# Transformer layer with paged latent attention, pooling branch and convolutional gated FFN

A Trainium2 kernel in raw Bass, and a series of changes to it. Each change is traced through the code, then its result is given.

The kernel streams most weight slabs by DMA into two `raw` buffers; in the FFN, as in most groups, the scalar engine copies each into `w_hi` and the vector engine writes the remainder to `w_lo`, so that the tensor engine multiplies float32 data as float32r high and low halves. The FFN runs 11 chunks of 12 slabs each. In every chunk, eight up slabs fill `ps` banks 0 to 3 and four down slabs (`d` from 0 to 3) each fill four banks, alternating between 4 to 7 and 0 to 3. The scalar and vector engines turn the up results into `hid_hi` and `hid_lo`, and the vector engine adds each down output to a tile of `x1`. Counting semaphores order the engines: `hi_ready`, `lo_ready` and `slab_used` for the slabs, `dn_done` for the first three outputs of each down slab (the fourth raises `slab_used`), and `dn_taken` for those already read from `ps`.

## The inputs

The reference program's inputs, by name, type and shape:

~~~text
x_prompt: float32 [1, 256, 2048]
x_sample: float32 [8, 8, 2048]
cache_kv_latent: float32 [1, 80, 128, 512]
cache_k_rope: float32 [1, 80, 128, 64]
page_table: int32 [8, 8]
state_pool: float32 [1, 8, 15, 1024]
state_conv: float32 [1, 8, 2, 5632]
norm_attn_g: float32 [1, 2048]
w_in: float32 [1, 2048, 8768]
b_gates: float32 [1, 2, 2048]
kv_norm_g: float32 [1, 512]
w_uk: float32 [1, 512, 16, 128]
w_uv: float32 [1, 512, 16, 128]
w_attn_out: float32 [1, 2048, 2048]
w_pool_group: float32 [1, 4, 256, 256]
pool_scale: float32 [1, 1024]
w_pool_out: float32 [1, 1024, 2048]
w_o: float32 [1, 2048, 2048]
norm_ffn_g: float32 [1, 2048]
w_up: float32 [1, 2048, 11264]
conv_w: float32 [1, 3, 5632]
conv_b: float32 [1, 5632]
w_down: float32 [1, 5632, 2048]
norm_final_g: float32 [2048]
~~~

## The kernel

This version passes the check below. Parts that the changes do not touch are left out, as marked.

~~~python
from contextlib import ExitStack
import concourse.bass as bass
from concourse import mybir
F32 = mybir.dt.float32
F32R = mybir.dt.float32r
I32 = mybir.dt.int32
ACT = mybir.ActivationFunctionType
ALU = mybir.AluOpType
AX = mybir.AxisListType
P = 128
D, NP, NB, NT = 2048, 256, 8, 8
NS = NB * NT
T = NP + NS
KD = D // P
H, DN, DR, DV, R = 16, 128, 64, 128, 512
RT = R // P
PAST, PAGE = 1024, 128
NPG = PAST // PAGE
PW, BUF = 1024, 15
PT_ = PW // P
FF, CW = 5632, 3
FT = FF // P
SCALE = float(DN + DR) ** -0.5
EPS = 1e-6
NEG = -1e30
SLAB = 16 * P
PSEG, SSEG = BUF + NP, BUF + NT
PEXT = PSEG + NB * SSEG
CPS, CSS = CW - 1 + NP, CW - 1 + NT
CEXT = CPS + NB * CSS
FPC = 4
NCH = FT // FPC
ORDER = [("ckv", 4), ("pool", 8), ("q_rope", 8), ("krope_group", 2), ("gate_b", 16), ("pool_out", 8),
# ... lines 34 to 36 left out
NSLAB = 0
# ... lines 38 to 40 left out
GS = G0["sample"]
NDENSE = NSLAB - 2 * NB
QUAD = NPG // 2
TCOL = R + DR
def dense_index(g):
    return g if g < GS else g - 2 * NB
def split_index(g):
    return g - (4 if g > G0["ukt"] else 0) - (4 if g > G0["uv2"] else 0)
def raw_index(g):
    return dense_index(g) - (2 if g >= G0["ukt"] + 4 else 0) - (2 if g >= G0["uv2"] + 4 else 0)
NWHOLE = G0["ffn"] - split_index(G0["ffn"])
VEC = {}
NVEC = 0
# ... lines 54 to 57 left out
CST = {}
NCST = 0
# ... lines 60 to 63 left out
def program(nc, slabs, x, vecs, consts, cache_t, cache, pages, pool_hist, conv_hist,
# ... lines 65 to 67 left out
    def region(nbytes):
        at = place[0]
        place[0] += nbytes + (-nbytes) % 64
        assert place[0] <= nc.sbuf_usable_end, place
        return at
    def sb(name, shape, dt=F32, at=None):
        n = 4
        for d in shape[1:]:
            n *= d
        return nc.alloc_sbuf_tensor_at(name, shape, dt, offset=region(n) if at is None else at)
    with ExitStack() as ctx:
        def sem(name):
            return ctx.enter_context(nc.semaphore(name))
# ... lines 81 to 99 left out
        TB = KD * T * 4
# ... lines 101 to 153 left out
        qr_s = sb("qr_s", [DR, NB, NT, H], at=left)
        h2_hi = sb("h2_hi", [P, KD, T], F32R, at=r1)
        h2_lo = sb("h2_lo", [P, KD, T], F32R, at=r1 + TB)
        hid_hi = sb("hid_hi", [P, FPC, T], F32R, at=a_reg)
        hid_lo = sb("hid_lo", [P, FPC, T], F32R, at=a_reg + FPC * T * 4)
        aext = sb("aext", [P, 2, CEXT], at=a_reg + 2 * FPC * T * 4)
        cv = sb("cv", [P, 3, CEXT], at=a_reg + 13312)
        silu = sb("silu", [P, 2, CEXT], at=b_reg)
        hid32 = sb("hid32", [P, 2, T], at=b_reg + 4096)
        chist = sb("chist", [P, FT, NB, CW - 1], at=b_reg + 8192)
        cstate = sb("cstate", [P, FT, 1 + NB, CW - 1], at=b_reg + 12288)
        ps = ctx.enter_context(nc.psum_tensor("ps", [P, 8, 512], F32))
        def col(name, i):
            return vec[:, VEC[name] + i:VEC[name] + i + 1]
        def const(name, n=None):
            return cst[:, CST[name]:CST[name] + n]
        ident, ones = const("ident", P), const("ones", P)
        x_in = [sem(f"x_in{i}") for i in range(4)]
        vec_in, hist_in, again_in, chist_in = (sem(n) for n in ("vec_in", "hist_in", "again_in", "chist_in"))
        acc_step = [sem(f"acc_step{i}") for i in range(4)]
        raw_full = [sem("raw_full0"), sem("raw_full1")]
        hi_ready, lo_ready = sem("hi_ready"), sem("lo_ready")
        slab_used, slab_taken = sem("slab_used"), sem("slab_taken")
        sq_done, sum_done, norm, h_32, h_hi_r, h_lo_r = ([sem(f"{n}{i}") for i in range(4)] for n in
                                                         ("sq_done", "sum_done", "norm", "h_32", "h_hi_r", "h_lo_r"))
        u_zero, u_hist, st_done = sem("u_zero"), sem("u_hist"), sem("st_done")
        pool_step, pooled_r, pool_hi, pool_lo = (sem(n) for n in ("pool_step", "pooled_r", "pool_hi", "pool_lo"))
        op_32, op_hi_r, op_lo_r = sem("op_32"), sem("op_hi_r"), sem("op_lo_r")
        kr_copied, kr_step, kr_ready = sem("kr_copied"), sem("kr_step"), sem("kr_ready")
        qr_copied, qr_step, qr_ready = sem("qr_copied"), sem("qr_step"), sem("qr_ready")
        sc_done, sc_masked, mx_done, ex_done, rc_done, pn_done, pt_done, pt_taken, pv_done, ohi_done, olo_done = (
            sem("p_" + n) for n in ("sc_done", "sc_masked", "mx_done", "ex_done", "rc_done", "pn_done", "pt_done",
                                    "pt_taken", "pv_done", "ohi_done", "olo_done"))
        qrs_ready, cn_done, cn_taken = sem("qrs_ready"), sem("cn_done"), sem("cn_taken")
        t_full = [sem("t_full0"), sem("t_full1")]
        c_full, c_used = [sem("c_full0"), sem("c_full1")], sem("c_used")
        (ss_done, sn_done, sx_step, sx_done, sr_step, spn_done, spt_done, spt_act, spt_dve, spv_done, sl_done,
         ql_hi_r, ql_lo_r) = (
            sem("s_" + n) for n in ("ss_done", "sn_done", "sx_step", "sx_done", "sr_step", "spn_done", "spt_done",
                                    "spt_act", "spt_dve", "spv_done", "sl_done", "ql_hi_r", "ql_lo_r"))
        om_hi = sem("om_hi")
        whole_full = [sem("whole_full0"), sem("whole_full1")]
        mg_step, mg_32, mg_hi, mg_lo = sem("mg_step"), sem("mg_32"), sem("mg_hi"), sem("mg_lo")
        ah_ready, a_ready, cv_step, silu_r, hd_32, hd_hi, hd_lo = (
            sem("f_" + n) for n in ("ah_ready", "a_ready", "cv_step", "silu_r", "hd_32",
                                    "hd_hi", "hd_lo"))
        a_zero, cs_done, dn_done, dn_taken = sem("f_a_zero"), sem("f_cs_done"), sem("f_dn_done"), sem("f_dn_taken")
        y_step, out_sem = sem("y_step"), sem("out_sem")
        def page_halves(w, q):
            return (w[q][:, :].rearrange("p (a c) -> p a c", a=QUAD),
                    t_raw[q][:, :].rearrange("p (a c) -> p a c", a=QUAD)[:, :, 0:R])
        block = ctx.enter_context(nc.Block())
        @block.sync
        def _(sp):
            for c in range(4):
                sp.dma_start(xT[:, 4 * c:4 * c + 4, :], x[:, 4 * c:4 * c + 4, :]).then_inc(x_in[c], 16)
            sp.dma_start(raw[0], slabs[0]).then_inc(raw_full[0], 16)
            sp.dma_start(vec[:, :], vecs).then_inc(vec_in, 16)
            sp.dma_start(cst[:, :], consts).then_inc(vec_in, 16)
            sp.dma_start(page_sb[:, :], pages).then_inc(vec_in, 16)
            sp.dma_start(raw[1], slabs[1]).then_inc(raw_full[1], 16)
            sp.dma_start(hist[:, :, :], pool_hist).then_inc(hist_in, 16)
            def stream(g0, g1):
                d0 = dense_index(g0)
                with sp.Fori(d0 // 2, (d0 + g1 - g0) // 2) as i:
                    for s in range(2):
                        sp.wait_ge(lo_ready, i * 2 + (split_index(g0) - d0 + s - 1))
                        sp.dma_start(raw[s], slabs[i * 2 + s]).then_inc(raw_full[s], 16)
            stream(2, G0["ukt"])
            def pages_of(b, q):
                first = b * NPG + q * QUAD
                return nc.values_load_multi_w_load_instructions(
                    page_sb[0:1, first:first + QUAD], engines=(mybir.EngineType.SP,), min_val=0, max_val=n_phys - 1)[1]
            def whole_slabs(name, free):
                for q in range(2):
                    sp.wait_ge(slab_used, free + q + 1)
                    sp.dma_start(whole[2 + q], slabs[dense_index(G0[name] + 2 + q)]).then_inc(whole_full[q], 16)
            def into_raw(g):
                sp.dma_start(raw[g % 2], slabs[dense_index(g)]).then_inc(raw_full[g % 2], 16)
            def by_latent(b, q):
                pages4 = pages_of(b, q)
                for j in range(QUAD):
                    sp.dma_start(t_raw[q][:, j * TCOL:(j + 1) * TCOL],
                                 cache_t[bass.ds(pages4[j], 1)].rearrange("a p c -> (a p) c")).then_inc(t_full[q], 16)
            def by_token(b, q):
                if b:
                    sp.wait_ge(c_used, 2 * (b - 1) + q + 1)
                else:
                    sp.wait_ge(slab_used, G0["ukt"])
                pages4 = pages_of(b, q)
                for j in range(QUAD):
                    sp.dma_start(c_raw[q][:, j * R:(j + 1) * R],
                                 cache[bass.ds(pages4[j], 1)].rearrange("a p c -> (a p) c")).then_inc(c_full[q], 16)
            for q in range(2):
                sp.wait_ge(lo_ready, G0["ukt"] + q - 1)
                into_raw(G0["ukt"] + q)
            whole_slabs("ukt", G0["ukt"] - 2)
# ... lines 251 to 280 left out
        def _(pool):
            def halves_lo(n, lo, src, hi):
                for k in range(KD):
                    pool.wait_ge(h_hi_r[n], k + 1)
                    nc.gpsimd.tensor_tensor(lo[:, k, :], src[:, k, :], hi[:, k, :], ALU.subtract).then_inc(h_lo_r[n], 1)
# ... lines 286 to 303 left out
            for odd in range(2):
                pool.wait_ge(u_hist, 3) if odd == 0 else pool.wait_ge(qrs_ready, 1)
                for j in range(8):
                    last = nc.gpsimd.tensor_copy(qr_s[:, :, :, 2 * j + odd], qr[64 * odd:64 * odd + 64, j, NP:T]
# ... lines 308 to 320 left out
            def history(f, s):
                nc.gpsimd.tensor_copy(sa[s][:, :, 0:CW - 1], chist[:, bass.ds(f, 1), :, :].rearrange(
                    "p a b t -> p (a b) t")).then_inc(ah_ready, 1)
            def state(f, s):
                nc.gpsimd.tensor_copy(cstate[:, bass.ds(f, 1), 0, :], aext[:, s:s + 1, NP:CPS]).then_inc(cs_done, 1)
                nc.gpsimd.tensor_copy(cstate[:, bass.ds(f, 1), 1:, :].rearrange("p a b t -> p (a b) t"),
                                      sa[s][:, :, NT:CSS]).then_inc(cs_done, 1)
# ... lines 328 to 339 left out
        def _(act):
            def copy(out, in_):
                return nc.scalar.activation(out, in_, ACT.Copy)
            def split(g):
                if 0 <= g - GS < 2 * NB:
                    act.wait_ge(t_full[g % 2], 64 * ((g - GS) // 2 + 1))
                    copy(*page_halves(w_hi, g % 2)).then_inc(hi_ready, 1)
                else:
                    act.wait_ge(raw_full[g % 2], 16 * (raw_index(g) // 2 + 1))
                    copy(w_hi[g % 2][:, :], raw[g % 2]).then_inc(hi_ready, 1)
            def steps(name, take, last=False):
                g0 = G0[name]
                n = dict(ORDER)[name]
                with act.Fori(0, n // 2) as i:
                    for s in range(2):
                        act.wait_ge(slab_used, i * 2 + (g0 + s + 1))
                        act.wait_ge(raw_full[s], i * 16 + 16 * (raw_index(g0 + 2) // 2 + 1))
                        copy(w_hi[s][:, :], raw[s]).then_inc(hi_ready, 1)
                        take(i, s)
            def split_after(g):
                act.wait_ge(slab_used, g + 1)
                split(g + 2)
            def square(n, src, k):
                nc.scalar.activation(sq[:, k, :], src[:, k, :], ACT.Square).then_inc(sq_done[n], 1)
            def root(n):
                act.wait_ge(norm[n], 1)
                nc.scalar.activation(rstd[:, :], nv[:, :], ACT.Sqrt).then_inc(norm[n], 1)
            def halves_hi(n, out, src, tiles):
                for k in range(tiles):
                    act.wait_ge(h_32[n], k + 1)
                    copy(out[:, k, :], src[:, k, :]).then_inc(h_hi_r[n], 1)
# ... lines 371 to 402 left out
            def gate(buf, bias):
                def take(i, s):
                    k = i * 2 + s
                    nc.scalar.activation(buf[:, bass.ds(k, 1), :].rearrange("p a t -> p (a t)"), ps[:, s, 0:T],
                                         ACT.Sigmoid, bias=vec[:, bass.ds(i * 2 + (s + VEC[bias]), 1)]
                                         ).then_inc(slab_taken, 1)
                return take
            def take_rope(i, s):
                j = i * 2 + s
                act.wait_ge(qr_ready, i * 2 + (s + 1))
                copy(qr[:, bass.ds(j, 1), :].rearrange("p a t -> p (a t)"), ps[:, s, 0:T])
                for q in range(4):
                    last = copy(qsw[32 * q:32 * q + 32, s, :], ps[32 * (q ^ 1):32 * (q ^ 1) + 32, s, 0:T])
                last.then_inc(slab_taken, 1)
# ... lines 417 to 461 left out
            for i in range(H + 3):
                if i < H:
                    act.wait_ge(mx_done, 2 * (i + 1))
                    for q in range(2):
                        c0, c1 = (0, P) if q == 0 else (P, 3 * P)
                        nc.scalar.activation(sm[:, i % 3, c0:c1], sm[:, i % 3, c0:c1], ACT.Exp,
                                             bias=nmx[:, 2 * i + q:2 * i + q + 1],
# ... lines 469 to 494 left out
            def query_hi(b):
                copy(ql_hi[:, b % 2, :], qlat[:, b, :, :].rearrange("p j c -> p (j c)")).then_inc(ql_hi_r, 1)
# ... lines 497 to 529 left out
            def take_merged(i, s):
                act.wait_ge(mg_32, i * 2 + (s + 1))
                copy(m_hi[:, bass.ds(i * 2 + s, 1), :].rearrange("p a t -> p (a t)"), m32[:, s, :]).then_inc(mg_hi, 1)
# ... lines 533 to 535 left out
            def take_o(i, s):
                k = i * 2 + s
                act.wait_ge(slab_taken, i * 2 + (G0["w_o"] + s + 1))
                nc.scalar.activation(sq[:, bass.ds(k, 1), :], x1[:, bass.ds(k, 1), :], ACT.Square).then_inc(sq_done[2], 1)
# ... lines 540 to 545 left out
            def chunk(c, last_chunk):
                for l in range(12):
# ... lines 548 to 557 left out
                    if last_chunk and l >= 8:
                        for k in range(4 * (l - 8), 4 * (l - 8) + 4):
                            act.wait_ge(dn_taken, 16 * NCH + k + 1)
                            square(3, x1, k)
                    if l < 8 and not s:
                        act.wait_ge(ah_ready, c * FPC + (f + 1))
                        bank = 2 * (f % 2)
                        copy(aext[:, f % 2, CW - 1:CPS], ps[:, bank, 0:NP])
                        copy(aext[:, f % 2, CPS:].rearrange("p (b t) -> p b t", b=NB)[:, :, CW - 1:],
                             ps[:, bank, NP:T].rearrange("p (b t) -> p b t", b=NB)).then_inc(a_ready, 1)
                        act.wait_ge(cv_step, c * 3 * FPC + 3 * (f + 1))
                        nc.scalar.activation(silu[:, f % 2, CW - 1:], cv[:, 2, CW - 1:], ACT.Silu,
# ... lines 570 to 575 left out
        def _(dve):
            def tt(out, a, b, op):
                return nc.vector.tensor_tensor(out, a, b, op)
            def lo_of(s):
                tt(w_lo[s][:, :], raw[s], w_hi[s][:, :], ALU.subtract).then_inc(lo_ready, 1)
            def split(g):
                dve.wait_ge(hi_ready, split_index(g) + 1)
                if 0 <= g - GS < 2 * NB:
                    for f in range(2):
                        nc.vector.tensor_copy(k_rope[g % 2][:, :, f * DR:f * DR + DR],
                                              t_raw[g % 2][f * DR:f * DR + DR, :].rearrange(
                                                  "p (a c) -> p a c", a=QUAD)[:, :, R:])
                    out, src = page_halves(w_lo, g % 2)
                    tt(out, src, page_halves(w_hi, g % 2)[0], ALU.subtract).then_inc(lo_ready, 1)
                else:
                    lo_of(g % 2)
            def acc_start(n):
                nc.vector.memset(na[:, :], 0.0).then_inc(acc_step[n], 1)
            def acc_add(n, k):
                dve.wait_ge(sq_done[n], k + 1)
                dve.wait_ge(acc_step[n], k + 1)
                tile = sq[:, k, :] if isinstance(k, int) else sq[:, bass.ds(k, 1), :].rearrange("p a t -> p (a t)")
                tt(na[:, :], na[:, :], tile, ALU.add).then_inc(acc_step[n], 1)
            def steps(name, take):
                g0 = G0[name]
                with dve.Fori(0, dict(ORDER)[name] // 2) as i:
                    for s in range(2):
                        dve.wait_ge(hi_ready, i * 2 + (split_index(g0 + 1) + s + 2))
                        lo_of(s)
                        take(i, s)
# ... lines 606 to 620 left out
            def normed(n, out, src, gain, tiles, done):
                for k in range(tiles):
                    nc.vector.scalar_tensor_tensor(out=out[:, k, :], in0=src[:, k, :], scalar=col(gain, k),
                                                   in1=rstd[:, :], op0=ALU.mult, op1=ALU.mult).then_inc(done, 1)
            def halves_lo(n, lo, src, hi, tiles):
                for k in range(tiles):
                    dve.wait_ge(h_hi_r[n], k + 1)
                    tt(lo[:, k, :], src[:, k, :], hi[:, k, :], ALU.subtract).then_inc(h_lo_r[n], 1)
# ... lines 629 to 674 left out
            def pool_low(j):
                dve.wait_ge(pool_hi, j + 1)
                tt(p_lo[:, 2 * j:2 * j + 2, :], pl[:, j % 2, :, :], p_hi[:, 2 * j:2 * j + 2, :], ALU.subtract
                   ).then_inc(pool_lo, 1)
# ... lines 679 to 702 left out
            def take_rope(i, s):
                dve.wait_ge(slab_taken, i * 2 + (G0["q_rope"] + s + 1))
                t = qr[:, bass.ds(i * 2 + s, 1), :].rearrange("p a t -> p (a t)")
                tt(t, t, const("cos", T), ALU.mult).then_inc(qr_step, 1)
                tt(qsw[:, s, :], qsw[:, s, :], const("sin", T), ALU.mult).then_inc(qr_step, 1)
                dve.wait_ge(qr_step, i * 4 + 2 * (s + 1))
                tt(t, t, qsw[:, s, :], ALU.add).then_inc(qr_ready, 1)
# ... lines 710 to 725 left out
            def take_pool_out(i, s):
                dve.wait_ge(slab_used, i * 2 + (G0["pool_out"] + s + 1))
                for j in range(2):
                    g = gate_b[:, bass.ds(i * 4 + (2 * s + j), 1), :].rearrange("p a t -> p (a t)")
                    last = tt(g, ps[:, s + 2 * j, 0:T], g, ALU.mult)
                last.then_inc(slab_taken, 1)
# ... lines 732 to 736 left out
            for i in range(H + 4):
                if i < H:
# ... lines 739 to 745 left out
                    for q in range(2):
                        c0, c1 = (0, P) if q == 0 else (P, 3 * P)
                        nc.vector.tensor_reduce(nmx[:, 2 * i + q:2 * i + q + 1], sm[:, i % 3, c0:c1], AX.X, ALU.max,
                                                negate=True).then_inc(mx_done, 1)
                if 1 <= i < H + 1:
# ... lines 751 to 754 left out
                    for q in range(2):
                        c0, c1 = (0, P) if q == 0 else (P, 3 * P)
                        nc.vector.tensor_scalar(sm[:, h % 3, c0:c1], sm[:, h % 3, c0:c1],
                                                rinv[:, 2 * h + q:2 * h + q + 1], None, ALU.mult).then_inc(pn_done, 1)
# ... lines 759 to 794 left out
                tt(o_lo[:, 4 * j:4 * j + 4, NP:T], ps[:, g % 2, 0:4 * NS].rearrange("p (h t) -> p h t", h=4),
                   o_hi[:, 4 * j:4 * j + 4, NP:T], ALU.subtract).then_inc(slab_taken, 1)
                if j >= 2:
                    split(G0["attn_out"] + j - 2)
            def take_merged(i, s):
                k = i * 2 + s
                dve.wait_ge(slab_used, i * 2 + (G0["attn_out"] + s + 1))
                tt(mt[:, s, :], ps[:, s, 0:T], gate_a[:, bass.ds(k, 1), :].rearrange("p a t -> p (a t)"), ALU.mult
                   ).then_inc(slab_taken, 1)
                dve.wait_ge(slab_taken, i * 2 + (G0["attn_out"] + s + 1))
                tt(m32[:, s, :], mt[:, s, :], gate_b[:, bass.ds(k, 1), :].rearrange("p a t -> p (a t)"), ALU.add
                   ).then_inc(mg_32, 1)
                dve.wait_ge(mg_hi, i * 2 + (s + 1))
                tt(m_lo[:, bass.ds(k, 1), :].rearrange("p a t -> p (a t)"), m32[:, s, :],
                   m_hi[:, bass.ds(k, 1), :].rearrange("p a t -> p (a t)"), ALU.subtract).then_inc(mg_lo, 1)
            steps("attn_out", take_merged)
            dve.wait_ge(again_in, 16)
            def take_o(i, s):
                k = i * 2 + s
                dve.wait_ge(slab_used, i * 2 + (G0["w_o"] + s + 1))
                tt(x1[:, bass.ds(k, 1), :].rearrange("p a t -> p (a t)"), ps[:, s, 0:T],
                   x_again[:, bass.ds(k, 1), :].rearrange("p a t -> p (a t)"), ALU.add).then_inc(slab_taken, 1)
                acc_add(2, k)
            acc_start(2)
            steps("w_o", take_o)
            rsqrt(2, D)
            normed(2, sq, x1, "g_ffn", KD, h_32[2])
            nc.vector.memset(nmx[:, 1:2], 0.0).then_inc(dn_taken, 16)
            def chunk(c, last_chunk):
                for l in range(12):
                    s = l % 2
                    f = l // 2
                    g = c * 12 + (G0["ffn"] + l)
                    if l < 8 and s:
                        vb = 2 * (f % 2) + 1
                        dve.wait_ge(slab_used, g + 1)
                        dve.wait_ge(silu_r, c * FPC + (f + 1))
                        nc.vector.tensor_tensor(hid32[:, f % 2, 0:NP], ps[:, vb, 0:NP], silu[:, f % 2, CW - 1:CPS],
                                                ALU.mult)
                        tt(hid32[:, f % 2, NP:T].rearrange("p (b t) -> p b t", b=NB),
                           ps[:, vb, NP:T].rearrange("p (b t) -> p b t", b=NB),
                           silu[:, f % 2, CPS:].rearrange("p (b t) -> p b t", b=NB)[:, :, CW - 1:],
                           ALU.mult).then_inc(hd_32, 1)
                        dve.wait_ge(hd_32, c * FPC + (f + 1))
                        dve.wait_ge(hd_hi, c * FPC + (f + 1))
                        tt(hid_lo[:, f, :], hid32[:, f % 2, :], hid_hi[:, f, :], ALU.subtract).then_inc(hd_lo, 1)
                    if l >= 8:
                        for n in range(4):
                            bank = 4 * (1 - s) + n
                            k = 4 * (l - 8) + n
                            if n < 3:
                                dve.wait_ge(dn_done, c * 12 + (3 * (l - 8) + n + 1))
                            else:
                                dve.wait_ge(slab_used, g + 1)
                            tt(x1[:, k, :], ps[:, bank, 0:T], x1[:, k, :], ALU.add).then_inc(dn_taken, 1)
                        if last_chunk:
                            for k in range(4 * (l - 8), 4 * (l - 8) + 4):
                                acc_add(3, k)
                    if not (last_chunk and l >= 10):
                        dve.wait_ge(hi_ready, g + (3 - NWHOLE))
                        lo_of(s)
                    if l < 8 and not s:
                        dve.wait_ge(a_ready, c * FPC + (f + 1))
                        dve.wait_ge(ah_ready, c * FPC + (f + 1))
                        a = aext[:, f % 2, :]
                        for j in range(CW):
                            w = vec[:, bass.ds(c * FPC + (VEC["conv_w"] + j * FT + f), 1)]
                            src = a[:, j:CEXT - (CW - 1 - j)]
                            dst = cv[:, j, CW - 1:]
                            if j == 0:
                                nc.vector.tensor_scalar(dst, src, w, None, ALU.mult).then_inc(cv_step, 1)
                            else:
                                dve.wait_ge(cv_step, c * 3 * FPC + (3 * f + j))
                                nc.vector.scalar_tensor_tensor(out=dst, in0=src, scalar=w, in1=cv[:, j - 1, CW - 1:],
                                                               op0=ALU.mult, op1=ALU.add).then_inc(cv_step, 1)
            with dve.Fori(0, NCH - 1) as c:
                chunk(c, False)
            acc_start(3)
            chunk(NCH - 1, True)
            rsqrt(3, D)
            for k in range(KD):
                nc.vector.scalar_tensor_tensor(out=x1[:, k, :], in0=x1[:, k, :], scalar=col("g_fin", k),
                                               in1=rstd[:, :], op0=ALU.mult, op1=ALU.mult).then_inc(y_step, 1)
        @block.tensor
        def _(pe):
            def mm(out, a, b, start, stop, **kw):
                return nc.tensor.matmul(out, a, b, start=start, stop=stop, **kw)
            def blk(w, n, m=1):
                return w[:, n * P:(n + m) * P]
            def slab(s, g, outs, per_out=False, before=None, free=True, whole_before=0):
                pe.wait_ge(hi_ready, g + (1 - whole_before))
                if free:
                    pe.wait_ge(slab_taken, g - 1)
                if per_out:
                    pe.wait_ge(lo_ready, g + (1 - whole_before))
                def high(out, terms):
                    for k, (w, hi, lo) in enumerate(terms):
                        if before is not None:
                            before(k)
                        mm(out, w(w_hi[s]), hi, k == 0, False)
                        mm(out, w(w_hi[s]), lo, False, False)
                def low(out, terms):
                    for k, (w, hi, lo) in enumerate(terms):
                        last = mm(out, w(w_lo[s]), hi, False, k == len(terms) - 1)
                    return last
                if per_out:
                    for out, terms in outs:
                        high(out, terms)
                        last = low(out, terms)
                else:
                    for out, terms in outs:
                        high(out, terms)
                    pe.wait_ge(lo_ready, g + (1 - whole_before))
                    for out, terms in outs:
                        last = low(out, terms)
                last.then_inc(slab_used, 1)
            def wb(n, m=1):
                return lambda w: blk(w, n, m)
            def dense(s, hi, lo):
                return [(ps[:, s, 0:T], [(wb(k), hi[:, k, :], lo[:, k, :]) for k in range(KD)])]
            def group(name, outs_of, before=None, **kw):
                g0 = G0[name]
                kw["whole_before"] = g0 - split_index(g0)
                if before is not None:
                    slab(0, g0, outs_of(0), before=before, **kw)
                    slab(1, g0 + 1, outs_of(1), **kw)
                with pe.Fori(0 if before is None else 1, dict(ORDER)[name] // 2) as i:
                    for s in range(2):
                        slab(s, i * 2 + (g0 + s), outs_of(s), **kw)
            def sum_squares(n, tiles):
                pe.wait_ge(acc_step[n], tiles + 1)
                mm(ps[:, 7, 0:T], ones, na[:, :], True, True).then_inc(sum_done[n], 1)
            pe.wait_ge(vec_in, 48)
            sum_squares(0, KD)
            def wait_h(n):
                def before(k):
                    pe.wait_ge(h_hi_r[n], k + 1)
                    pe.wait_ge(h_lo_r[n], k + 1)
                return before
            slab(0, 0, dense(0, h_hi, h_lo), before=wait_h(0), free=False)
            slab(1, 1, dense(1, h_hi, h_lo), free=False)
# ... lines 936 to 1017 left out
            for b in range(NB):
                if b < 4:
                    pe.wait_ge(olo_done, H)
                else:
                    pe.wait_ge(cn_taken, b - 3)
                for r in range(RT):
# ... lines 1024 to 1027 left out
            def slab_ready(g, j, nth):
                if j < 2:
                    pe.wait_ge(raw_full[j], 16 * (raw_index(g) // 2 + 1))
                else:
                    pe.wait_ge(whole_full[j % 2], 16 * nth)
                pe.wait_ge(slab_taken, g - 1)
# ... lines 1034 to 1062 left out
            def values(b, q):
                pe.wait_ge(c_full[q], 64 * (b + 1))
                for a in range(QUAD):
                    pg = q * QUAD + a
                    for r in range(RT):
                        last = mm(ps[:, 6, r * P:r * P + P], c_raw[q][:, a * R + r * P:a * R + r * P + P],
                                  spt[:, pg * P:pg * P + P], pg == 0 and r == 0, False, skip_group_check=True)
                last.then_inc(c_used, 1)
# ... lines 1071 to 1080 left out
                                            sp_[:, pg * P:pg * P + P], ident)
                    nc.tensor.transpose(ps[0:NT, 7, P:2 * P], sp_[:, PAST:PAST + NT], ident).then_inc(spt_done, 1)
                if i < NB:
                    score(i, 1)
                    out = ps[:, 7, 0:NT]
                    if i:
                        pe.wait_ge(spt_act, i)
                    t0 = NP + NT * i
                    for r in range(RT):
                        mm(out, qlat[:, i, r, :], c32[:, r, t0:t0 + NT], r == 0, False)
                    mm(out, qr_s[0:DR, i, :, :].rearrange("p t h -> p (t h)"), kr[0:DR, t0:t0 + NT], False, True
                       ).then_inc(ss_done, 1)
                if i:
                    pe.wait_ge(spt_act, b + 1)
                    pe.wait_ge(spt_dve, b + 1)
                    if b:
                        pe.wait_ge(sl_done, b)
                    values(b, 0)
                    values(b, 1)
                    for r in range(RT):
                        last = mm(ps[:, 6, r * P:r * P + P], cnew[:, b, r * P:r * P + P], sptn[:, :], False,
                                  r == RT - 1, skip_group_check=True)
                    last.then_inc(spv_done, 1)
            pe.wait_ge(sl_done, NB)
            for j in range(4):
                g = G0["uv2"] + j
                slab_ready(g, j, 2)
                for hh in range(4):
                    for r in range(RT):
                        last = mm(ps[:, g % 2, hh * NS:(hh + 1) * NS].rearrange("p (b t) -> p b t", b=NB),
                                  blk(whole[j], 4 * r + hh), ola[:, :, r, (4 * j + hh) * NT:(4 * j + hh + 1) * NT],
                                  r == 0, r == RT - 1)
                last.then_inc(slab_used, 1)
            group("attn_out", lambda s: dense(s, o_hi, o_lo),
                  before=lambda k: pe.wait_ge(slab_taken, G0["uv2"] + k // 4 + 1))
            group("w_o", lambda s: dense(s, m_hi, m_lo), before=lambda k: pe.wait_ge(mg_lo, k + 1))
            sum_squares(2, KD)
            pe.wait_ge(norm[2], 1)
            pe.wait_ge(dn_taken, 16)
            with pe.Fori(0, NCH) as c:
                for l in range(8):
                    s, f = l % 2, l // 2
                    if s == 0:
                        if f >= 2:
                            pe.wait_ge(a_ready, c * FPC + (f - 1))
                    elif f >= 2:
                        pe.wait_ge(hd_32, c * FPC + (f - 1))
                    if l == 0:
                        pe.wait_ge(dn_taken, c * 16 + 16)
                    slab(s, c * 12 + (G0["ffn"] + l),
                         [(ps[:, 2 * (f % 2) + s, 0:T], [(wb(k), h2_hi[:, k, :], h2_lo[:, k, :]) for k in range(KD)])],
                         free=False, before=wait_h(2) if l == 0 else None, whole_before=NWHOLE)
                for d in range(4):
                    s = d % 2
                    g = c * 12 + (G0["ffn"] + 8 + d)
                    pe.wait_ge(hi_ready, g + (1 - NWHOLE))
                    pe.wait_ge(lo_ready, g + (1 - NWHOLE))
                    banks = [4 * (1 - s) + n for n in range(4)]
                    order = ([(n, k) for k in range(FPC) for n in range(4)] if d == 0 else
                             [(n, k) for n in range(4) for k in range(FPC)])
                    for n, k in order:
                        if d == 0 and n == 0:
                            pe.wait_ge(hd_hi, c * FPC + (k + 1))
                            pe.wait_ge(hd_lo, c * FPC + (k + 1))
                        if d >= 2 and k == 0:
                            pe.wait_ge(dn_taken, c * 16 + (16 + 4 * (d - 2) + n + 1))
                        out = ps[:, banks[n], 0:T]
                        w = 4 * n + k
                        mm(out, blk(w_hi[s], w), hid_hi[:, k, :], k == 0, False)
                        mm(out, blk(w_hi[s], w), hid_lo[:, k, :], False, False)
                        last = mm(out, blk(w_lo[s], w), hid_hi[:, k, :], False, k == FPC - 1)
                        if k == FPC - 1:
                            last.then_inc(dn_done if n < 3 else slab_used, 1)
            sum_squares(3, KD)
def _tables():
    import numpy as np
    t = np.zeros((P, NCST), np.float32)
    half = DR // 2
    inv = (np.float32(10000.0) ** (-np.arange(half, dtype=np.float32) / np.float32(half))).astype(np.float32)
    pos = np.concatenate([np.arange(NP), np.tile(PAST + np.arange(NT), NB)]).astype(np.float32)
    ang = (pos[None, :] * inv[:, None]).astype(np.float32).astype(np.float64)
    t[:, CST["cos"]:CST["cos"] + T] = np.tile(np.cos(ang), (4, 1))
    t[:, CST["sin"]:CST["sin"] + T] = np.concatenate([-np.sin(ang), np.sin(ang)] * 2)
    tri = np.where(np.arange(P)[None, :] <= np.arange(P)[:, None], 0.0, NEG)
    t[:, CST["mask"]:CST["mask"] + P] = tri
    t[:, CST["mask"] + 2 * P:CST["mask"] + 3 * P] = tri
    t[:, CST["mask_new"]:CST["mask_new"] + NT] = np.where(np.arange(NT)[None, :] <= (np.arange(P) // H)[:, None],
                                                          0.0, NEG)
    t[:, CST["inv_cnt"]:CST["inv_cnt"] + BUF] = 1.0 / np.arange(1, BUF + 1)
    t[:, CST["ident"]:CST["ident"] + P] = np.eye(P)
    t[:, CST["ones"]:CST["ones"] + P] = 1.0
    return t
def _slabs(w_in, w_uk, w_uv, w_attn_out, w_pool_group, w_pool_out, w_o, w_up, w_down):
    import numpy as np
    out = np.empty((NDENSE, P, 16, P), np.float32)
    def put(name, blocks, off=0):
        g = dense_index(G0[name]) + off
        out[g:g + len(blocks)] = blocks.transpose(0, 2, 1, 3)
    def tiles(w):
        return w.reshape(w.shape[0] // P, P, w.shape[1] // P, P).transpose(2, 0, 1, 3)
    qc = H * (DN + DR)
    q = w_in[:, :qc].reshape(D, H, DN + DR)
    put("q_nope", tiles(q[:, :, :DN].reshape(D, H * DN)))
    put("q_rope", tiles(q[:, :, DN:].reshape(D, H * DR)))
    put("ckv", tiles(w_in[:, qc:qc + R]))
    k = w_in[:, qc + R:qc + R + DR]
    put("krope_group", tiles(np.concatenate([k, k], 1)))
    c = qc + R + DR
    put("pool", tiles(w_in[:, c:c + PW]))
    put("gate_a", tiles(w_in[:, c + PW:c + PW + D]))
    put("gate_b", tiles(w_in[:, c + PW + D:]))
    g = w_pool_group.reshape(4, 2, P, 2, P).transpose(0, 3, 1, 2, 4)
    put("krope_group", g.reshape(1, 16, P, P), 1)
    put("pool_out", tiles(w_pool_out).reshape(8, 16, P, P))
# ... lines 1195 to 1204 left out
    put("ffn", np.concatenate([up, down], 1).reshape(NCH * 12, 16, P, P))
    return out.reshape(NDENSE, P, SLAB)
def kernel(x_prompt, x_sample, cache_kv_latent, cache_k_rope, page_table, state_pool, state_conv, norm_attn_g, w_in,
           b_gates, kv_norm_g, w_uk, w_uv, w_attn_out, w_pool_group, pool_scale, w_pool_out, w_o, norm_ffn_g, w_up,
# ... lines 1209 to 1212 left out
    def arr(a):
        return np.asarray(a)
    def cols(*vs):
        return np.concatenate([arr(v).reshape(-1, P).T for v in vs], 1)
    nc = bacc.Bacc("TRN2", target_bir_lowering=False, num_devices=1, dynamic_dma_scratch_size=1024)
    xx = np.concatenate([arr(x_prompt).reshape(NP, D), arr(x_sample).reshape(NS, D)])
# ... lines 1219 to 1235 left out
    aps = [nc.dram_tensor("in_" + n, a.shape, mybir.dt.from_np(a.dtype), kind="ExternalInput").ap()
# ... lines 1237 to 1239 left out
    aps += [nc.dram_tensor("out_" + n, s, F32, kind="ExternalOutput").ap() for n, s in shapes.items()]
# ... lines 1241 to 1246 left out
    conv = r["out_conv"].transpose(2, 3, 1, 0).reshape(1 + NB, CW - 1, FF)
    return (yy[:NP].reshape(1, NP, D), yy[NP:].reshape(NB, NT, D),
            kv[:NP].reshape(1, 1, NP, R), kr[:NP].reshape(1, 1, NP, DR),
            kv[NP:].reshape(1, NB, NT, R), kr[NP:].reshape(1, NB, NT, DR),
# ... lines 1251 to 1253 left out
~~~

## The check

Each version is built for the chip and then run in the instruction-level simulator with its race detector on. The run must end, and the outputs must be finite and agree with the reference within bounds. A version can fail by a data race (a PSUM bank conflict among them), a semaphore race, a deadlock, NaN or inf, wrong values, a read of memory that it has not written, or a refusal by the build. The simulator fills memory that was never written with NaN and refuses most reads of bytes that still belong to an earlier tile.

## Change 1, to the kernel above

~~~diff
--- before.py
+++ after.py
@@ -1143,7 +1143,7 @@
                             pe.wait_ge(hd_hi, c * FPC + (k + 1))
                             pe.wait_ge(hd_lo, c * FPC + (k + 1))
                         if d >= 2 and k == 0:
-                            pe.wait_ge(dn_taken, c * 16 + (16 + 4 * (d - 2) + n + 1))
+                            pe.wait_ge(dn_taken, c * 16 + (16 + 8 * (d - 2) + n + 1))
                         out = ps[:, banks[n], 0:T]
                         w = 4 * n + k
                         mm(out, blk(w_hi[s], w), hid_hi[:, k, :], k == 0, False)
~~~

The change raises the `dn_taken` count that the tensor engine awaits before each output of the down slab at `d == 3`. Two things are to be checked: whether the vector engine can reach every awaited `dn_taken` count without needing matmuls queued behind that wait, and whether each count covers the last read of the `ps` bank that `banks[n]` names.

At `d == 2` the awaited count stays 16c + 17 + n; at `d == 3` it becomes 16c + 25 + n. The vector engine reaches the latter with its add of output n of `d == 2`, at `l == 10`. That add waits for `dn_done` at 12c + 7 + n, or for `slab_used` when n is 3. Both are raised by matmuls of `d == 2`, issued before any of `d == 3`.

Before reaching this wait the tensor engine has passed `lo_ready` for the `d == 3` slab, which `lo_of(s)` raised at `l == 9`. The vector engine therefore stands beyond its `l == 9` work, and only the `l == 10` adds lie between it and the count. For `d == 2` the awaited adds are those of `d == 0`, which need no matmul later than those of `d == 0`. No wait closes a circle.

`banks[n]` is 4 + n at `d == 2`, last read by the `d == 0` add at 16c + 17 + n, exactly the awaited count. At `d == 3` it is n, last read by the `d == 1` add at 16c + 21 + n. The awaited count is four adds later, so each read is finished.

Verdict: it passes the check.

Result: the version passed the check.

## Change 2, to the kernel above

~~~diff
--- before.py
+++ after.py
@@ -1126,7 +1126,7 @@
                     elif f >= 2:
                         pe.wait_ge(hd_32, c * FPC + (f - 1))
                     if l == 0:
-                        pe.wait_ge(dn_taken, c * 16 + 16)
+                        pe.wait_ge(dn_taken, c * 16 + 8)
                     slab(s, c * 12 + (G0["ffn"] + l),
                          [(ps[:, 2 * (f % 2) + s, 0:T], [(wb(k), h2_hi[:, k, :], h2_lo[:, k, :]) for k in range(KD)])],
                          free=False, before=wait_h(2) if l == 0 else None, whole_before=NWHOLE)
~~~

The change lowers the `dn_taken` count that the tensor engine awaits at `l == 0` of each chunk from `c * 16 + 16` to `c * 16 + 8`. Two things are to be checked: whether that count covers the last read of every `ps` bank that the up slabs overwrite, and whether the down slab at `d == 0` finds its banks already read.

Up slab `l == 0` writes bank 0. In chunk c - 1 the vector engine last reads bank 0 at `l == 11`, where `bank = 4 * (1 - s) + n` gives n; that add for n = 0 raises `dn_taken` to 16c + 13. The new count, 16c + 8, is reached at the end of the `d == 1` adds, and the `d == 3` wait for n = 3 had already asked for it. The new wait therefore holds nothing.

The other waits before the first matmul do not help. `hi_ready` counts scalar-engine copies, `wait_h(2)` asks for counts already met in chunk 0, `free=False` skips `slab_taken`, and `lo_ready` is awaited only after the high products. From c = 1 on, the tensor engine can finish `d == 3` and write bank 0 while the vector engine is still reading output 0 of that slab from it.

Down slab `d == 0` writes banks 4 to 7, last read at `l == 10` of chunk c - 1. Its first matmul waits for `hd_lo` at `c * FPC + (k + 1)`, raised by the vector engine behind all 16 of those adds. That place holds; the first unordered pair is at bank 0.

Verdict: it fails with a data race.

Result: the version failed with a data race.

~~~text
PsumBankConflict: PSUM bank conflict (core 0): PE WRITE(ps) and the earlier DVE READ(ps) both use PSUM bank 0, partitions 0-31, and nothing orders them: the earlier instruction is DVE instruction #659 and engine PE is only synchronized with DVE instructions through #653. Two engines may not access one 2048-byte PSUM bank within the same 32-partition quadrant at the same time, reads included and whether or not their bytes overlap (here partitions 0-127 on DVE and 0-127 on PE): the bank is one single-ported RAM per partition and the hardware does not arbitrate. On trn2 the NEFF runs to completion and NRT reports TRAINIUM_NC_ERROR_TYPE_PSUM_COLLISION (NRT_EXEC_COMPLETED_WITH_ERR, code 1004), a colliding read can return corrupted data and a colliding Activation or DVE write is mostly dropped; measured for every pairing of a PE write, an Activation read or write and a DVE read or write in one block, clean across quadrants and across banks. Order the two with a semaphore wait, or put them on different banks. (neuron-cc's scheduler fences such pairs, in a pass concourse does not run; Tile serializes the accesses to each PSUM bank.)
[cut]
~~~

## Change 3, on top of change 1

~~~diff
--- before.py
+++ after.py
@@ -199,6 +199,8 @@
                                     "hd_hi", "hd_lo"))
         a_zero, cs_done, dn_done, dn_taken = sem("f_a_zero"), sem("f_cs_done"), sem("f_dn_done"), sem("f_dn_taken")
         y_step, out_sem = sem("y_step"), sem("out_sem")
+        def down_bank(d, n):
+            return n if d == 1 else 4 + n
         def page_halves(w, q):
             return (w[q][:, :].rearrange("p (a c) -> p a c", a=QUAD),
                     t_raw[q][:, :].rearrange("p (a c) -> p a c", a=QUAD)[:, :, 0:R])
@@ -1135,7 +1137,9 @@
                     g = c * 12 + (G0["ffn"] + 8 + d)
                     pe.wait_ge(hi_ready, g + (1 - NWHOLE))
                     pe.wait_ge(lo_ready, g + (1 - NWHOLE))
-                    banks = [4 * (1 - s) + n for n in range(4)]
+                    banks = [down_bank(d, n) for n in range(4)]
+                    if d == 0:
+                        pe.wait_ge(dn_taken, c * 16 + 16)
                     order = ([(n, k) for k in range(FPC) for n in range(4)] if d == 0 else
                              [(n, k) for n in range(4) for k in range(FPC)])
                     for n, k in order:
~~~

The change adds `down_bank`, takes the tensor engine's `banks` from it, and adds a `dn_taken` wait at `d == 0`. Two things are to be checked: whether the `dn_taken` waits cover the last read of each `ps` bank that `down_bank` hands out, and whether the vector engine's `bank` equals the tensor engine's `banks[n]` for every down slab.

`down_bank` gives banks 4 to 7 for `d` 0, 2 and 3, and banks 0 to 3 for `d == 1`. An add of output n of slab d brings `dn_taken` to 16c + 16 + 4d + n + 1. The waits ask for 16c + 16 at `l == 0` and `d == 0`, which is all of chunk c - 1; for 16c + 17 + n at `d == 2`, the add of `d == 0`; and for 16c + 25 + n at `d == 3`, the add of `d == 2`. No bank is overwritten while a read of it is still due, so the accesses are ordered.

The vector engine still computes `bank = 4 * (1 - s) + n`. At `l` 8, 9 and 10 this gives 4 + n, n and 4 + n, the same as the tensor engine. At `l == 11`, `s` is 1 and it gives n, while the tensor engine put the `d == 3` output into 4 + n.

Banks 0 to 3 still hold the `d == 1` sums, since the next up slab waits for all 16 adds. Each chunk therefore adds the product for tile 4 + n to `x1[:, 12 + n, :]` and drops the real one, so `x1` and the normalised output are wrong.

Verdict: it gives wrong values.

Result: the version gave wrong values.

~~~text
output 0 (1, 256, 2048): relative error 6.930e-01 (under 2e-2 is asked for); farthest at (0, 45, 2035): -71.74920654296875 for 85.21703338623047
output 1 (8, 8, 2048): relative error 6.905e-01 (under 2e-2 is asked for); farthest at (6, 1, 1919): -97.24647521972656 for 52.335994720458984
output 2 (1, 1, 256, 512): relative error 4.567e-07 (under 2e-2 is asked for); farthest at (0, 0, 35, 37): -16.002452850341797 for -16.002429962158203
output 3 (1, 1, 256, 64): relative error 1.809e-06 (under 2e-2 is asked for); farthest at (0, 0, 237, 1): -0.6498034596443176 for -0.6496933698654175
output 4 (1, 8, 8, 512): relative error 4.531e-07 (under 2e-2 is asked for); farthest at (0, 3, 1, 43): -17.800498962402344 for -17.800518035888672
[cut]
~~~

## Change 4, on top of change 1

~~~diff
--- before.py
+++ after.py
@@ -199,6 +199,8 @@
                                     "hd_hi", "hd_lo"))
         a_zero, cs_done, dn_done, dn_taken = sem("f_a_zero"), sem("f_cs_done"), sem("f_dn_done"), sem("f_dn_taken")
         y_step, out_sem = sem("y_step"), sem("out_sem")
+        def down_bank(d, n):
+            return n if d == 1 else 4 + n
         def page_halves(w, q):
             return (w[q][:, :].rearrange("p (a c) -> p a c", a=QUAD),
                     t_raw[q][:, :].rearrange("p (a c) -> p a c", a=QUAD)[:, :, 0:R])
@@ -840,7 +842,7 @@
                         tt(hid_lo[:, f, :], hid32[:, f % 2, :], hid_hi[:, f, :], ALU.subtract).then_inc(hd_lo, 1)
                     if l >= 8:
                         for n in range(4):
-                            bank = 4 * (1 - s) + n
+                            bank = down_bank(l - 8, n)
                             k = 4 * (l - 8) + n
                             if n < 3:
                                 dve.wait_ge(dn_done, c * 12 + (3 * (l - 8) + n + 1))
@@ -1126,7 +1128,7 @@
                     elif f >= 2:
                         pe.wait_ge(hd_32, c * FPC + (f - 1))
                     if l == 0:
-                        pe.wait_ge(dn_taken, c * 16 + 16)
+                        pe.wait_ge(dn_taken, c * 16 + 8)
                     slab(s, c * 12 + (G0["ffn"] + l),
                          [(ps[:, 2 * (f % 2) + s, 0:T], [(wb(k), h2_hi[:, k, :], h2_lo[:, k, :]) for k in range(KD)])],
                          free=False, before=wait_h(2) if l == 0 else None, whole_before=NWHOLE)
@@ -1135,7 +1137,9 @@
                     g = c * 12 + (G0["ffn"] + 8 + d)
                     pe.wait_ge(hi_ready, g + (1 - NWHOLE))
                     pe.wait_ge(lo_ready, g + (1 - NWHOLE))
-                    banks = [4 * (1 - s) + n for n in range(4)]
+                    banks = [down_bank(d, n) for n in range(4)]
+                    if d == 0:
+                        pe.wait_ge(dn_taken, c * 16 + 16)
                     order = ([(n, k) for k in range(FPC) for n in range(4)] if d == 0 else
                              [(n, k) for n in range(4) for k in range(FPC)])
                     for n, k in order:
~~~

The change lets `down_bank` choose the `ps` banks of the down slabs on both engines, lowers the `dn_taken` wait at `l == 0`, and adds one at `d == 0`. Two things are to be checked: whether the `dn_taken` wait at `d >= 2` covers the last read of `banks[n]`, and whether `c * 16 + 8` covers the last read of the banks the up slabs overwrite.

Output n of down slab d brings `dn_taken` to 16c + 16 + 4d + n + 1, and both engines take the bank from `down_bank` with the same d and n. At `d == 2` bank 4 + n was last read for `d == 0`, at 16c + 17 + n, and the wait asks for that count. At `d == 3` bank 4 + n was last read for `d == 2`, at 16c + 25 + n, and `16 + 8 * (d - 2) + n + 1` asks for exactly that. Those adds depend on matmuls already issued.

Up slabs write banks 0 to 3. Of the down slabs only `d == 1` uses them, and its adds in chunk c - 1 reach 16c + 5 to 16c + 8, so `c * 16 + 8` covers all four. The later adds of that chunk read banks 4 to 7 only, which up slabs do not touch.

Banks 4 to 7 are next written at `d == 0`, where `pe.wait_ge(dn_taken, c * 16 + 16)` covers the `d == 3` adds of chunk c - 1. Before `d == 1` refills banks 0 to 3, `d == 0` has awaited `hd_hi` and `hd_lo` for all four `k`, which follow the reads of the up results.

Verdict: it passes the check.

Result: the version passed the check.
